# A change to a kernel

A Trainium2 kernel in raw Bass. Each change is traced through the code before it is run; then its result is given, and at the end why.

## The inputs

From the reference program:

~~~python
D_MODEL = 1024
BATCH = 1
SEQ = 256
DEPTH = 2
GRID_W = 64
CTX_LEN = 256
N_MIXERS = 2
N_A = (DEPTH + 1) // 2
N_B = DEPTH // 2
D_MIX = D_MODEL
CHUNK = 128
CM_GROUPS = 8
CM_GROUP_DIM = D_MIX // CM_GROUPS
SSM_GROUP = 16
SSM_GROUPS = D_MIX // SSM_GROUP
SSM_STATE = 64
PEER_HEADS = 8
PEER_KEYS = 128
PEER_EXPERTS = PEER_KEYS * PEER_KEYS
PEER_TOPK = 16
PEER_DKEY = 512
PEER_DHALF = PEER_DKEY // 2
PEER_BLOCK = 128
N_MOD = 6
EPS = 1e-6
CHUNK_2 = 64
QBLOCK = 128
N_A_2 = DEPTH // 2
N_B_2 = DEPTH - N_A_2
FOX_HEADS = 16
FOX_HEAD_DIM = 64
FOX_WIDTH = FOX_HEADS * FOX_HEAD_DIM
MLA_HEADS = 16
MLA_NOPE = 128
MLA_ROPE = 64
MLA_V = 128
KV_LORA = 256
Q_LORA = 768
ROPE_THETA = 10000.0
D_FF = 2816
CONV_W = 3
_drawn_inputs = setup_inputs
def setup_inputs(seed=0):
    out = dict(first_inputs(seed))
    for name, value in second_inputs(seed + 1).items():
        if name != "x":
            out[name + "_2"] = value
    return out
def setup_inputs(seed=0):
    import zlib
    import numpy as np
    out = dict(_drawn_inputs(seed))
    spreads = {}
    factors = {'ctx': 8.0,
     'c_ctx': 8.0,
     'ada_b': 2.832,
     'norm1_g': 7.885,
     'norm2_g': 8.0,
     'final_g': 2.759,
     'cm_ln_g': 8.0,
     'cm_ln_b': 8.0,
     'cm_b_s': 8.0,
     'ssm_lam_re': 8.0,
     'ssm_lam_im': 3.269,
     'ssm_log_step': 4.484,
     'ssm_b_re': 4.671,
     'ssm_b_im': 4.797,
     'ssm_c_re': 4.796,
     'ssm_c_im': 4.724,
     'peer_w_q': 3.276,
     'peer_keys': 3.295,
     'peer_u': 3.658,
     'peer_v': 3.252,
     'fox_norm_2': 8.0,
     'kv_in_norm_2': 8.0,
     'kv_norm_2': 8.0,
     'mla_norm_2': 8.0,
     'q_norm_2': 8.0,
     'ffn_norm_2': 4.926,
     'ffn_conv_b_2': 8.0,
     'final_norm_2': 2.839}
    for name, (base, spread) in spreads.items():
        noise = np.random.default_rng([zlib.crc32(name.encode()), seed]).standard_normal(out[name].shape)
        drawn = base * np.exp(spread * noise) if base else spread * noise
        out[name] = __import__('jax').numpy.asarray(drawn.astype(out[name].dtype))
    for name, factor in factors.items():
        out[name] = (out[name] * factor).astype(out[name].dtype)
    return out
~~~

## The kernel

This version passes the check below. Parts that the changes do not touch are left out, as marked.

~~~python
import math
from contextlib import ExitStack
import numpy as np
import concourse.bass as bass
from concourse import mybir
ALU = mybir.AluOpType
ACT = mybir.ActivationFunctionType
F32 = mybir.dt.float32
U32 = mybir.dt.uint32
F22 = mybir.dt.float32r
HIGH = 0xFFFFF000
AX_X = mybir.AxisListType.X
ds = bass.ds
P = 128
D = 1024
KT = D // P
SEQ = 256
TOK = 2 * SEQ
# ... lines 19 to 21 left out
GRID_W = 64
BLK = 2048
COLS = BLK // KT
SLOTS = 4
HEADS, KEYS, TOPK, DHALF = 8, 128, 16, 256
EXPERTS = KEYS * KEYS
RING = 8
GROUPS, GDIM, STATE = 64, 16, 64
# ... lines 30 to 32 left out
CG = 8
FOX_H, FOX_D = 16, 64
# ... lines 35 to 46 left out
C_ID, C_TRI, C_FOX, C_MLA, C_COS, C_SIN, C_IOTA = 0, 128, 512, 896, 1280, 1536, 1792
# ... lines 48 to 50 left out
    def __init__(self, sem, credit=0):
        self.sem, self.total, self.credit = sem, credit, credit
    def plan(self, n):
        base = self.total
        self.total += n
        return base
class Chain:
    def __init__(self, sem):
        self.sem, self.n, self.it, self.per = sem, 0, None, 0
    def link(self, eng, ins):
        self.n += 1
        ins.then_inc(self.sem, 1)
        eng.wait_ge(self.sem, self.n if self.it is None else self.it * self.per + self.n)
# ... lines 64 to 70 left out
    def __init__(self, sync=None, pe=None, act=None, dve=None, pool=None):
        self.sync, self.pe, self.act, self.dve, self.pool = sync, pe, act, dve, pool
def program(nc, t):
    with ExitStack() as ctx:
# ... lines 75 to 86 left out
        HT = sb("HT", [P, KT, TOK])
        W = sb("W", [P, SLOTS, BLK])
        CON = sb("CON", [P, C_ALL])
        SM = sb("SM", [P, 512])
# ... lines 91 to 97 left out
        PS = ctx.enter_context(nc.psum_tensor("PS", [P, 8, 512], F32))
# ... lines 99 to 103 left out
        lag_scr = dram("lag_scr", [GDIM, GROUPS // CG, 2 * T8, CG * GDIM])
# ... lines 105 to 115 left out
        IDENT = CON[:, C_ID:C_ID + P]
# ... lines 117 to 121 left out
        w_full = [sem(f"w_full{s}") for s in range(SLOTS)]
        w_used = [sem(f"w_used{s}") for s in range(SLOTS)]
        uses = [0] * SLOTS
        sums_taken = Signal(sem("sums_taken"), 64)
        x_ready = Signal(sem("x_ready"))
# ... lines 127 to 130 left out
        n_turned = Signal(sem("n_turned"))
        n_ht = Signal(sem("n_ht"))
# ... lines 133 to 136 left out
        v, a, g, pe, sp = nc.vector, nc.scalar, nc.gpsimd, nc.tensor, nc.sync
# ... lines 138 to 142 left out
        def load(slot, n, src, cols=BLK):
            sp.wait_ge(w_used[slot], n + 1)
            sp.dma_start(W[:, slot, 0:cols], src).then_inc(w_full[slot], 16)
# ... lines 146 to 154 left out
        def norm(src, tbs, gain=None, mod=None, dst=None, width=D, junk=None, out_ht=True, ht_off=0, grow=None, keep=False,
                 singly=False, to_ht=True):
# ... lines 157 to 325 left out
        def add_gated(gate_of, ntb, tmp, cols=COLS):
# ... lines 327 to 341 left out
        CTX_TB, X_TB = (2, 3), (0, 1)
        FILL = 24320
        SHIFT, SCALE, NGAIN = (view(FILL + i * D, D) for i in range(3))
# ... lines 345 to 348 left out
        G2C, G2X = view(22272, D), view(23296, D)
# ... lines 350 to 354 left out
        def drain(gen):
            for _ in gen:
                pass
        def use(slot):
            uses[slot] += 1
            return uses[slot] - 1
        ada_saved = Signal(sem("ada_saved"), 2)
# ... lines 362 to 366 left out
        class Rows:
            def __init__(self, n):
# ... lines 369 to 376 left out
            def load(self, j):
                load(self.slot_of[j], self.n[j], t["ada_w"][self.layer * 24 + self.grp * 8 + j])
# ... lines 379 to 396 left out
            def add_bias(self):
                v.wait_ge(bias_in.sem, 96 if self.n_th >= 4 else 64)
                if self.n_th >= 4:
                    v.wait_ge(mod_stored.sem, 64 * (self.n_th - 3))
                v.wait_ge(w_used[self.slot_of[7]], self.n[7] + 2)
                v.tensor_tensor(self.stage.rearrange("p (a e) -> p a e", a=2), PS[0:ADA_LANES, self.bank, :].rearrange("p (a e) -> p a e", a=2),
                                self.bias, ALU.add).then_inc(self.saved.sem, 1)
            def store(self):
                a.wait_ge(self.saved.sem, self.kept + 1)
                if self.stored:
                    a.wait_ge(mod_stored.sem, self.stored)
                to = mod_scr[self.layer, :, self.grp * 2 * D:(self.grp + 1) * 2 * D].rearrange("w (j c e) -> w j c e", j=8, c=4)
# ... lines 409 to 422 stand in the diff
                rows_ = mod_scr[self.layer, self.who, first:first + 2 * D]
                eng.dma_start(AR[:, FILL:FILL + 2 * D], row(rows_)).then_inc(self.rows_in.sem, 16)
                eng.dma_start(NGAIN, row(t["norm2_g" if self.which else "norm1_g"][self.layer])).then_inc(self.rows_in.sem, 16)
            def stats(self, which=(0, 1)):
                yield from until("act", self.row0)
                for i in which:
                    tb = self.tbs[i]
                    a.wait_ge(*self.ready[i])
                    a.activation(H[:, tb, :], XA[:, tb, :], ACT.Square, accum_out=SUMSQ[:, i:i + 1]).then_inc(n_sumsq.sem, 1)
                    yield from until("act", self.row0 + i + 1)
            def roots(self, which=(0, 1)):
                yield from until("act", self.row0 + 7)
                for i in which:
                    a.wait_ge(n_var.sem, self.va + i + 1)
                    a.activation(STD[:, i:i + 1], VAR[:, i:i + 1], ACT.Sqrt).then_inc(n_std.sem, 1)
            def turned(self, which=(0, 1)):
                for b in range(2 * which[0], 2 * which[-1] + 2):
                    yield from until("act", self.row0 + 19 + 2 * b)
                    i, q = divmod(b, 2)
# ... lines 442 to 458 stand in the diff
                    v.wait_ge(n_std.sem, self.sd + i + 1)
                    dve.link(v, v.reciprocal(RSTD[:, i:i + 1], STD[:, i:i + 1]))
                    dve.link(v, v.scalar_tensor_tensor(H[:, tb, :], XA[:, tb, :], RSTD[:, i:i + 1], SCALE, ALU.mult, ALU.mult))
                    yield from until("dve", self.row0 + 11 + 2 * i)
                    v.tensor_tensor(H[:, tb, :], H[:, tb, :], SHIFT, ALU.add).then_inc(n_h.sem, 1)
            def pe(self, which=(0, 1)):
                for b in range(2 * which[0], 2 * which[-1] + 2):
# ... lines 466 to 472 stand in the diff
                    mm.then_inc(n_turned.sem, 1)
        sum_done, var_done, v_done, mix_done, mixed, added = (Signal(sem("cm_" + n)) for n in ("sum", "var", "v", "spatial", "mixed", "added"))
        class Mixer:
            MEAN, NMEAN, VARV, STDV, RV = (SM[:, 24 + 4 * i:28 + 4 * i] for i in range(5))
            IN, OUT = 1.8, 2.0
            def __init__(self, tbs, banks, ht_at, row0=0, ln=None):
# ... lines 479 to 635 left out
            def dve_out(self, b):
# ... lines 637 to 640 left out
                cols = slice(b * COLS, (b + 1) * COLS)
# ... lines 642 to 649 left out
        NCH = GROUPS // CG
        A8R = SM[:, 64:192].rearrange("p (r g) -> p r g", r=2)
        A8S = SM[:, 192:320].rearrange("p (r g) -> p r g", r=2)
        class Matrices:
            def __init__(self):
# ... lines 655 to 684 left out
            N_K = T8 * 16
            def load(self, eng):
                for dst, name in ((self.LR[:, 0], "ssm_lr"), (self.LI[:, 0], "ssm_li"), (self.LOGS[:, 0], "ssm_ls"), (self.BR, "ssm_br"),
                                  (self.BI, "ssm_bi"), (self.CR, "ssm_cr"), (self.CI, "ssm_ci")):
                    eng.dma_start(dst, t[name]).then_inc(self.par_in, 16)
# ... lines 690 to 698 left out
            def act_turned(self, c, half):
                a.wait_ge(self.mt_sums, 2 * c + half + 1)
# ... lines 701 to 711 stand in the diff
                a.wait_ge(self.mout_done, c + 1)
# ... lines 713 to 733 stand in the diff
                    for r in range(2):
                        mm = pe.matmul(PS[:, 4, i * 2 * GDIM:(i + 1) * 2 * GDIM], MIN[:, r, i, :], CST[:, r, i, :],
                                       start=(r == 0), stop=(r == 1))
                mm.then_inc(self.k_sums, 1)
            @staticmethod
            def link(ins):
                dve.link(v, ins)
# ... lines 741 to 812 left out
            def dve(self):
# ... lines 814 to 821 left out
                for c in range(NCH):
                    MIN, CST, MOUT = self.MIN[c % 2], self.CST[c % 2], self.MOUT[c % 2]
# ... lines 824 to 827 left out
                    for d in range(2):
                        half, cols = slice(d * STATE, (d + 1) * STATE), slice(d * GDIM, (d + 1) * GDIM)
# ... lines 830 to 850 left out
        u_used, v_used = Signal(sem("u_used")), Signal(sem("v_used"), RING)
        key_in = [sem(f"key_in{s}") for s in range(2)]
        q_saved, q_sums = Signal(sem("q_saved"), 2), Signal(sem("q_sums"))
        s_sums, s_saved = Signal(sem("s_sums")), Signal(sem("s_saved"))
        ids_ready, top_shift, exp_done = Signal(sem("ids_ready")), Signal(sem("top_shift")), Signal(sem("exp_done"))
# ... lines 856 to 861 left out
        qw_full, qw_used = ([sem(f"query_{n}{p}") for p in range(3)] for n in ("full", "used"))
        class Peer:
            UV = view(0, RING, 2 * D)
            KEY = view(16384, 2, 4, KEYS)
            QT = view(17408, 4, 2 * P)
            S = view(18432, 2, 2, KEYS)
# ... lines 868 to 870 left out
            HP = P // 2
# ... lines 872 to 882 left out
            ACTV = SM[:, 308:340].rearrange("p (t k) -> p t k", t=2)
            GELU = SM[:, 372:404].rearrange("p (t k) -> p t k", t=2)
# ... lines 885 to 892 stand in the diff
                self.rb = ring_use[0]
# ... lines 894 to 902 stand in the diff
                self.gd, self.wr, self.dr = gelu_done.plan(self.rows), w_ready.plan(self.rows), diag_ready.plan(self.rows)
# ... lines 904 to 907 left out
            def first_tb(self, s):
                return self.streams[s // HEADS][0][0]
            def load_key(self, s):
                if s > 1:
                    sp.wait_ge(s_sums.sem, self.sm + s - 1)
                elif self.sm:
                    sp.wait_ge(s_sums.sem, self.sm)
                sp.dma_start(self.KEY[:, s % 2], t["peer_keys"][self.layer, :, s % HEADS].rearrange("p a b k -> p (a b) k")
# ... lines 916 to 922 stand in the diff
                    sp.wait_ge(qw_used[p], 2 * n - 1 + half)
# ... lines 924 to 936 stand in the diff
                        self.load_query(s, half)
                for s in range(2):
                    self.load_key(s)
                sp.wait_ge(n_h.sem, norm2d.h_at)
# ... lines 941 to 952 left out
                for s in range(self.heads - 3, self.heads):
                    for half in range(2):
                        sp.wait_ge(*self.query_used(s, half))
            def sync(self, fill):
                for s in range(3):
# ... lines 958 to 963 stand in the diff
                        next(fill, None)
                        if s + 3 < self.heads:
                            if i == 1:
                                self.load_key(s + 3)
                            if i in (self.Q_ROWS // 2 + 2, self.Q_ROWS + 1):
# ... lines 969 to 974 stand in the diff
                    if j % 2 == 0:
                        pe.wait_ge(*self.query_full(s, j // 2))
                    pe.wait_ge(q_saved.sem, self.qs + 4 * s + j - 1)
                    weights = self.query_weights(s, j // 2)
# ... lines 979 to 984 left out
            def scores(self, s):
                pe.wait_ge(key_in[s % 2], (self.kb + s // 2 + 1) * 16)
                pe.wait_ge(q_saved.sem, self.qs + 4 * s + 4)
                if self.sv + s:
                    pe.wait_ge(s_saved.sem, self.sv + s)
                for j in range(2):
                    for half in range(2):
                        for c in range(2):
                            mm = pe.matmul(PS[:, 2, (2 * j + half) * KEYS:(2 * j + half + 1) * KEYS],
# ... lines 994 to 1006 stand in the diff
                    s, i = divmod(r, 2 * TOPK)
                    now["pe"] = r
                    if i == 0 and s + 2 < self.heads:
                        if (s + 2) % HEADS == 0:
                            pe.wait_ge(sums_taken.sem, self.ht_at[(s + 2) // HEADS])
# ... lines 1012 to 1030 left out
                drain(fill)
            def save_query(self, s, j):
                if j % 2:
# ... lines 1034 to 1059 stand in the diff
                    for k in range(TOPK):
                        r = u * TOPK + k
# ... lines 1062 to 1104 left out
                yield
            def choose(self, u):
# ... lines 1107 to 1113 stand in the diff
                dve.link(v, v.tensor_tensor(self.CAND.rearrange("p (a b) -> p a b", a=TOPK),
                                            TV[:, 0, :].unsqueeze(2).to_broadcast([P, TOPK, TOPK]),
# ... lines 1116 to 1139 left out
            def add_rows(self, u):
# ... lines 1141 to 1146 left out
                for i in range(2):
                    for c in range(2):
                        out, here, cols = slice(i * self.HP, (i + 1) * self.HP), slice(c * self.HP, (c + 1) * self.HP), slice(c * 512, (c + 1) * 512)
                        one = v.tensor_tensor(self.YG[out, cols], PS[here, 4 + (u % 2) * 2 + i, :], gate[here, cols], ALU.mult)
                dve.link(v, one)
                v.tensor_tensor(XA[:, tb, :], XA[:, tb, :], self.YG, ALU.add).then_inc(y_taken.sem, 1)
# ... lines 1153 to 1161 stand in the diff
                self.gates(0)
                for u in range(self.units):
                    if u % (2 * HEADS) == 0:
                        v.wait_ge(n_h.sem, self.streams[u // (2 * HEADS)][2])
# ... lines 1166 to 1195 left out
        class Ends:
            GAINS = [view(FILL + i * D, D) for i in range(2)]
            JUNK = view(FILL + 2 * D, D)
            def __init__(self, row0):
                self.row0 = row0
                self.xr = x_ready.total - 2
                self.ss, self.va, self.sd, self.hh = n_sumsq.plan(4), n_var.plan(4), n_std.plan(4), n_h.plan(4)
                self.tu, self.ht = n_turned.plan(4), n_ht.plan(4)
            def load(self):
                for one, gain in zip(self.GAINS, (t["final_g"], t["fox_norm"])):
                    sp.dma_start(one, row(gain)).then_inc(ends_in, 16)
# ... lines 1207 to 1364 left out
            def act_turned(self, c):
                a.wait_ge(ut_sums.sem, self.us + c + 1)
                if c and self.who:
                    a.wait_ge(v_sums.sem, self.vs + c)
                a.copy(self.ut(c), PS[:, self.turn_banks[c % len(self.turn_banks)], 0:CG * XB].rearrange("p (g k) -> p g k", g=CG)
                       ).then_inc(ut_saved.sem, 1)
# ... lines 1371 to 1397 left out
            def dve(self):
                for c in range(NCH):
                    yield from until("dve", self.chunk_row + c * self.CHUNK + 8)
                    self.dve_backward(c)
# ... lines 1402 to 1408 left out
            def __init__(self, states, row0):
                self.states, self.row0 = states, row0
                self.si = step_in.plan(16)
            def load(self):
                sp.dma_start(AR[:, FILL + 4352:FILL + 4608], step_scr).then_inc(step_in.sem, 16)
# ... lines 1414 to 1432 left out
            def __init__(self, row0):
                self.row0 = row0
# ... lines 1435 to 1471 left out
        G1X, TMP, SG = view(27392, D), view(28416, 2, COLS), view(28928, 2, COLS)
        in_sums, scan, placed = sem("ssm_in_sums"), sem("ssm_scan"), sem("ssm_placed")
        slo_in, dt_in = ([sem(f"ssm_{n}{u}") for u in range(3)] for n in ("slo_in", "lags_in"))
        y_sums, y_saved, yt_sums, sg_done = (sem("ssm_" + n) for n in ("y_sums", "y_saved", "y_turned", "sigmoid"))
# ... lines 1476 to 1491 left out
            def act_keep(self, c):
                a.wait_ge(state_sums, c + 1)
                if c >= 2:
                    a.wait_ge(v_sums.sem, self.vs + c - 1)
                a.copy(STATES_T[c % 2], PS[:, self.SUM_BANKS[c % 2], :].rearrange("p (i x) -> p i x", i=2)).then_inc(state_kept, 1)
# ... lines 1497 to 1541 left out
        class Outputs:
            NW, N_D, STEPS = 8, T8 * 16, 4
            def __init__(self, states):
                self.states = states
                self.n_out = [use(s) for _ in range(2) for s in range(4)]
                self.st = sums_taken.plan(NCH + 2 * self.NW)
                self.si = step_in.plan(16)
                self.gi = gate_in.plan(16)
# ... lines 1550 to 1613 left out
            def pe_turn(self, c):
                pe.wait_ge(y_saved, c + 1)
                if c >= 2:
                    pe.wait_ge(sums_taken.sem, self.st + c - 1)
                for s in range(T8):
                    mm = pe.transpose(PS[:, 4 + c % 2, s * XB:(s + 1) * XB], YC[c % 2][:, s, :], IDENT[0:XB, 0:XB])
                mm.then_inc(yt_sums, 1)
# ... lines 1621 to 1626 left out
            def sums(self, n, tb):
                return PS[:, self.bank(n, tb), tb * COLS:(tb + 1) * COLS]
            def pe_project(self):
                pe.wait_ge(sums_taken.sem, self.st + NCH)
                last = [(n, tb) for tb in range(2) for n in range(self.NW - 2, self.NW)]
                for n, tb in [(n, tb) for n in range(self.NW - 2) for tb in range(2)] + last:
# ... lines 1633 to 1639 left out
                    if tb:
                        mm.then_inc(w_used[s], 1)
                    elif n == self.NW - 1:
                        mm.then_inc(in_sums, 1)
            def act_project(self):
                for n in range(1, self.NW - 2, 2):
# ... lines 1646 to 1659 stand in the diff
                dve.link(v, v.tensor_tensor(x, self.sums(n - 1, tb), SG[:, tb, :], ALU.mult))
                dve.link(v, v.tensor_tensor(x, x, G1X[:, cols], ALU.mult))
# ... lines 1662 to 1674 left out
        prep = Matrices()
        bs_in = sem("cm_bias_in")
        cond_in, cond_done, con_in, ctx_in, x_in = (sem(n) for n in ("cond_in", "cond_done", "consts_in", "ctx_in", "x_in"))
        ada = [Rows(n) for n in range(6)]
        norm1c = Norm(0, 0, CTX_TB, (0, 1), (ctx_in, 16))
# ... lines 1680 to 1685 stand in the diff
        norm1x = Norm(0, 0, X_TB, (3,), (x_ready.sem, pos_ready), row0=0)
        mixx = Mixer(X_TB, (3,), norm1x.ht_at, row0=26)
# ... lines 1688 to 1694 stand in the diff
        statec = States(CTX_TB, (3,), (3,), (3,), [CTX_SLM], [CTX_UC], [CTX_UCG], lambda c: CTX_UT,
                        lambda c: [(16 * i, 16 * i + 16, CTX_V[i][:, :, :, c * CG:(c + 1) * CG]) for i in range(2)],
# ... lines 1697 to 1700 left out
        normd = Norm(1, 0, X_TB, (4, 5), [(x_ready.sem, x1_ready + 1), (x_ready.sem, x1_ready + 2)])
        statex = XStates(X_TB, (0, 1, 2, 3), (2, 3), (0, 1), X_SLM, X_UC, X_UCG, lambda c: UTL[:, c * CG:(c + 1) * CG, :],
# ... lines 1703 to 1711 stand in the diff
            sp.wait_ge(mod_stored.sem, 384)
            sp.dma_start(XA[:, 0:2, :], t["x"].rearrange("(t p) d -> p t d", p=P)).then_inc(x_in, 16)
            sp.wait_ge(prep.k_out, NCH * prep.N_K)
            sp.dma_start(H[:, 0:2, :], t["pos"].rearrange("(t p) d -> p t d", p=P)).then_inc(x_in, 16)
            sp.wait_ge(n_h.sem, norm2c.h_at)
# ... lines 1717 to 1805 left out
        def first_sync():
# ... lines 1807 to 1842 left out
            for b in range(1, 4):
                mixc.load_out(b)
                for at in (2 * b + 4, 2 * b + 5):
                    ada[4 + at // 8].load(at % 8)
# ... lines 1847 to 1852 stand in the diff
            sp.wait_ge(x_ready.sem, x1_ready + 2)
            sp.dma_start(SM[:, 64:64 + 4 * GROUPS], step_scr).then_inc(step_in.sem, 16)
# ... lines 1855 to 1880 left out
        def first_pe():
# ... lines 1882 to 1894 left out
            drain(ada[4].pe(blocks=range(2, 4)))
            prep.pe(5)
            drain(ada[4].pe(blocks=range(4, 6)))
            for b in range(4):
# ... lines 1899 to 1911 stand in the diff
            peer0.pe(fill_pe(), rest_of_matrices)
# ... lines 1913 to 1925 left out
            for c in range(1, NCH):
                outs.pe_out(c)
# ... lines 1928 to 1935 stand in the diff
            a.activation(CS, SM[:, 24:24 + 2 * KT].rearrange("p (k c) -> p k c", c=2), ACT.Silu).then_inc(cond_done, 1)
            prep.act_functions()
            drain(norm1c.stats())
            drain(norm1c.roots())
# ... lines 1940 to 1942 left out
            def matrices(c):
                for half in range(2):
                    prep.act_turned(c, half)
                prep.act_store(c)
# ... lines 1947 to 1966 left out
            matrices(5)
            for b in range(4):
# ... lines 1969 to 1981 stand in the diff
            a.wait_ge(prep.mout_out, 7 * 16)
            peer0.act(fill_act(), rest_of_matrices, first_block_norm())
            drain(normd.turned((0,)))
            drain(normd.stats((1,)))
# ... lines 1986 to 2002 left out
            for c in range(1, NCH):
                if c == 2:
                    outs.act_place(1, 0)
                if c == 3:
                    for q in range(1, 4):
                        outs.act_place(1, q)
                outs.act_save(c)
# ... lines 2010 to 2021 stand in the diff
                v.memset(PS[:, bank, :], 0.0).then_inc(ada_saved.sem, 1)
            prep.dve_arguments()
            drain(norm1c.variances())
# ... lines 2025 to 2027 left out
            matrices = prep.dve()
# ... lines 2029 to 2043 left out
            drain(mixc.dve_mix())
# ... lines 2045 to 2063 stand in the diff
                statex.dve_backward(c)
            def backward_of(j):
                if j % 7 == 0:
                    statex.dve_backward(NCH // 2 + j // 7 - 1)
# ... lines 2068 to 2077 stand in the diff
            g.dma_start(BS, t["cm_bs"]).then_inc(bs_in, 16)
            g.dma_start(CTX_LN, row(t["cm_ln"])).then_inc(bs_in, 16)
# ... lines 2080 to 2084 left out
            g.wait_ge(sums_taken.sem, mixc.tk + 16)
            norm2c.load(g)
# ... lines 2087 to 2093 stand in the diff
        PIECES = ((0, P), (P, 3 * P))
        SCORES = 3 * P
        att_sums, neg_ready, pv_sums = (sem("att_" + n) for n in ("sums", "negmax", "pv_sums"))
        s_taken, att_exp, pt_sums, pt_saved, o_taken = (primed("att_" + n) for n in ("s_taken", "exp", "turned", "pt_saved", "o_taken"))
        def fox(ht_at):
# ... lines 2099 to 2121 left out
            st = sums_taken.total - 8
# ... lines 2123 to 2309 left out
            def __init__(self, layer, tmp, turned_at):
                self.layer, self.tmp, self.turned_at = layer, tmp, turned_at
# ... lines 2312 to 2323 left out
            def act(self):
                for b in range(self.PIECES):
                    a.wait_ge(rows_masked, self.PIECES * self.layer + b + 1)
                    a.copy(self.place(0, b), self.tmp[:, b, :].rearrange("p (k t) -> p k t", k=4)).then_inc(n_ht.sem, 1)
# ... lines 2328 to 2361 left out
                def act():
                    for s in range(2):
                        save_high(s, 0)
                @staticmethod
                def dve():
                    v.wait_ge(first_in, 32 * (layer + 1))
                    for s in range(2):
                        split_block(s, 0)
# ... lines 2370 to 2787 left out
    rows = np.repeat(np.arange(SEQ // GRID_W, dtype=np.float32), GRID_W)
    cols = np.tile(np.arange(GRID_W, dtype=np.float32), SEQ // GRID_W)
# ... lines 2790 to 2823 left out
    both = lambda x: x[0].transpose(0, 2, 1).reshape(P, GROUPS)
# ... lines 2825 to 2835 left out
    half = ROPE // 2
# ... lines 2837 to 2865 left out
~~~

## The check

Each version is built for the chip and then run in the instruction-level simulator with its race detector on. The run must end, and the outputs must be finite and agree with the reference within bounds. A version can fail by a data race, a semaphore race, a deadlock, NaN or inf, wrong values, a read of memory that it has not written, or a refusal by the build. The simulator fills memory that was never written with NaN and refuses most reads of bytes that still belong to an earlier tile.

## Change 1, to the kernel above

~~~diff
--- before.py
+++ after.py
@@ -409,14 +409,15 @@
                 for c in range(4):
                     a.dma_start(to[:, :, c], self.stage[32 * c:32 * c + 2, :].rearrange("w (j e) -> w j e", j=8)).then_inc(mod_stored.sem, 16)
         class Norm:
-            def __init__(self, layer, which, tbs, banks, ready, row0=0):
+            def __init__(self, layer, which, tbs, banks, ready, row0=0, taken=sums_taken):
+                self.taken = taken
                 self.ready = ready if isinstance(ready, list) else [ready, ready]
                 self.layer, self.which, self.tbs, self.banks, self.row0 = layer, which, tbs, banks, row0
                 self.who = 1 if tbs == CTX_TB else 0
                 self.rows_in = c_rows_in if (layer, tbs) == (0, CTX_TB) else load_in
                 self.li = self.rows_in.plan(32)
                 self.ss, self.va, self.sd, self.hh = n_sumsq.plan(2), n_var.plan(2), n_std.plan(2), n_h.plan(2)
-                self.tu, self.tk = n_turned.plan(4), sums_taken.plan(4)
+                self.tu, self.tk = n_turned.plan(4), taken.plan(4)
                 self.ht_at, self.h_at = self.tk + 4, self.hh + 2
             def load(self, eng):
                 first = self.which * 3 * D
@@ -442,17 +443,19 @@
                     at = self.tbs[i] * P
                     a.wait_ge(n_turned.sem, self.tu + b + 1)
                     a.copy(HT[:, 4 * q:4 * q + 4, at:at + P],
-                           PS[:, self.banks[b % len(self.banks)], :].rearrange("p (k t) -> p k t", k=4)).then_inc(sums_taken.sem, 1)
+                           PS[:, self.banks[b % len(self.banks)], :].rearrange("p (k t) -> p k t", k=4)).then_inc(self.taken.sem, 1)
             def variances(self, which=(0, 1)):
                 for i in which:
                     yield from until("dve", self.row0 + 3)
                     v.wait_ge(n_sumsq.sem, self.ss + i + 1)
                     v.tensor_scalar(VAR[:, i:i + 1], SUMSQ[:, i:i + 1], 1.0 / D, EPS, ALU.mult, ALU.add).then_inc(n_var.sem, 1)
-            def apply(self, which=(0, 1)):
-                if 0 in which:
+            def scales(self):
+                v.wait_ge(self.rows_in.sem, self.li + 32)
+                dve.link(v, v.scalar_tensor_tensor(SCALE, SCALE, 1.0, NGAIN, ALU.add, ALU.mult))
+            def apply(self, which=(0, 1), scaled=False):
+                if 0 in which and not scaled:
                     yield from until("dve", self.row0 + 9)
-                    v.wait_ge(self.rows_in.sem, self.li + 32)
-                    dve.link(v, v.scalar_tensor_tensor(SCALE, SCALE, 1.0, NGAIN, ALU.add, ALU.mult))
+                    self.scales()
                 for i in which:
                     tb = self.tbs[i]
                     yield from until("dve", self.row0 + 10 + 2 * i)
@@ -466,7 +469,8 @@
                     yield from until("pe", self.row0 + 18 + 2 * b)
                     i, q = divmod(b, 2)
                     pe.wait_ge(n_h.sem, self.hh + i + 1)
-                    pe.wait_ge(sums_taken.sem, self.tk + b + 1 - len(self.banks))
+                    if b >= len(self.banks) or self.taken is sums_taken:
+                        pe.wait_ge(self.taken.sem, self.tk + b + 1 - len(self.banks))
                     for k in range(4):
                         mm = pe.transpose(PS[:, self.banks[b % len(self.banks)], k * P:(k + 1) * P],
                                           H[:, self.tbs[i], (4 * q + k) * P:(4 * q + k + 1) * P], IDENT)
@@ -701,11 +705,12 @@
                 if c:
                     a.wait_ge(self.mt_out, c * 32)
                 a.copy(self.MT[half].rearrange("p (b g) x -> p b (g x)", b=2), PS[:, 2:4, :]).then_inc(self.mt_saved, 1)
-            def act_store(self, c):
+            def act_keep(self, c):
                 a.wait_ge(self.k_sums, c + 1)
                 if c:
                     a.wait_ge(self.k_out, c * self.N_K)
                 a.copy(self.KS.rearrange("p d g x -> p g d x"), PS[:, 4, 0:2 * P].rearrange("p (g d x) -> p g d x", g=CG, d=2)).then_inc(self.k_saved, 1)
+            def act_states(self, c):
                 a.wait_ge(self.mt_saved, 2 * c + 2)
                 for half in range(2):
                     a.dma_start(min_scr[c, :, half * D:(half + 1) * D], self.MT[half].rearrange("p g x -> p (g x)")).then_inc(self.mt_out, 16)
@@ -713,21 +718,32 @@
                 if c:
                     a.wait_ge(self.mout_out, c * 16)
                 a.dma_start(mout_scr[c], self.MOUT[c % 2].rearrange("p r g x -> p (r g x)")).then_inc(self.mout_out, 16)
-                a.wait_ge(self.k_saved, c + 1)
+            def store_lags(self, eng, c):
+                eng.wait_ge(self.k_saved, c + 1)
                 for s in range(T8):
                     step = T8 - 1 if s else 2 * T8 - 1
-                    a.dma_start(lag_scr[:, c, s:s + step + 1:step], self.KS[s * GDIM:(s + 1) * GDIM].rearrange("p d g x -> p d (g x)")
+                    eng.dma_start(lag_scr[:, c, s:s + step + 1:step], self.KS[s * GDIM:(s + 1) * GDIM].rearrange("p d g x -> p d (g x)")
                                 ).then_inc(self.k_out, 16)
+            def act_store(self, c):
+                self.act_keep(c)
+                self.act_states(c)
+                self.store_lags(a, c)
             def pe(self, c):
+                for half in range(2):
+                    self.pe_turn(c, half)
+                self.pe_lags(c)
+            def pe_turn(self, c, half):
+                MIN = self.MIN[c % 2]
+                pe.wait_ge(self.min_done, c + 1)
+                if c + half:
+                    pe.wait_ge(self.mt_saved, 2 * c + half)
+                for b in range(CG):
+                    i, r = (half * CG + b) // 2, b % 2
+                    mm = pe.transpose(PS[:, 2 + b // 4, (b % 4) * P:(b % 4 + 1) * P], MIN[:, r, i, :], IDENT)
+                mm.then_inc(self.mt_sums, 1)
+            def pe_lags(self, c):
                 MIN, CST = self.MIN[c % 2], self.CST[c % 2]
                 pe.wait_ge(self.min_done, c + 1)
-                for half in range(2):
-                    if c + half:
-                        pe.wait_ge(self.mt_saved, 2 * c + half)
-                    for b in range(CG):
-                        i, r = (half * CG + b) // 2, b % 2
-                        mm = pe.transpose(PS[:, 2 + b // 4, (b % 4) * P:(b % 4 + 1) * P], MIN[:, r, i, :], IDENT)
-                    mm.then_inc(self.mt_sums, 1)
                 if c:
                     pe.wait_ge(self.k_saved, c)
                 for i in range(CG):
@@ -885,8 +901,8 @@
             GATE = SM[:, 436:468].rearrange("p (t k) -> p t k", t=2)
             WGT = SM[:, 340:372].rearrange("p (t k) -> p t k", t=2)
             Q_ROWS, SCORE_ROW, LEAD, DIAG_LEAD = 26, 29, 2, 1
-            def __init__(self, layer, streams, ht_at):
-                self.layer, self.streams, self.ht_at = layer, streams, ht_at
+            def __init__(self, layer, streams, ht_at, taken=sums_taken, n_first=None):
+                self.layer, self.streams, self.ht_at, self.taken = layer, streams, ht_at, taken
                 self.heads = HEADS * len(streams)
                 self.units = 2 * self.heads
                 self.rows = self.units * TOPK
@@ -894,9 +910,10 @@
                 ring_use[0] += self.rows // RING
                 self.kb = key_use[0]
                 key_use[0] += self.heads // 2
-                self.n_q = [(use(0), use(1)) for _ in range(self.heads)] if layer == 0 else None
+                self.n_q = [n_first] + [(use(0), use(1)) for _ in range(self.heads - 1)] if layer == 0 else None
                 self.w_at = list(uses)
                 self.uu, self.vu = u_used.plan(self.rows), v_used.plan(self.rows)
+                self.hs, self.hq = q_saved.plan(5), q_sums.plan(5)
                 self.qs, self.qm = q_saved.plan(4 * self.heads), q_sums.plan(2 * self.heads)
                 self.sm, self.sv = s_sums.plan(self.heads), s_saved.plan(self.heads)
                 self.ir, self.tsh, self.ed = ids_ready.plan(self.units), top_shift.plan(self.units), exp_done.plan(self.units)
@@ -916,7 +933,7 @@
                              ).then_inc(key_in[s % 2], 16)
             def load_query(self, s, half):
                 if self.layer == 0:
-                    load(half, self.n_q[s][half], t[f"peer_w_q{self.layer}"][(s % HEADS) * 2 + half])
+                    load(self.query_slot(s, half), self.n_q[s][half], t[f"peer_w_q{self.layer}"][(s % HEADS) * 2 + half])
                     return
                 p, n = s % 3, s // 3
                 if n:
@@ -924,13 +941,17 @@
                 elif p < 2:
                     sp.wait_ge(w_used[2 * p + half], self.w_at[2 * p + half] + 1)
                 sp.dma_start(self.query_weights(s, half), t[f"peer_w_q{self.layer}"][2 * s + half]).then_inc(qw_full[p], 16)
+            def query_slot(self, s, half):
+                return half if s else 2 + half
             def query_weights(self, s, half):
-                p = s % 3 if self.layer else 0
+                if self.layer == 0:
+                    return W[:, self.query_slot(s, half), :]
+                p = s % 3
                 return W[:, 2 * p + half, :] if p < 2 else (H if half else XA)[:, 2:4, :].rearrange("p t d -> p (t d)")
             def query_full(self, s, half):
-                return (qw_full[s % 3], (s // 3 + 1) * 32) if self.layer else (w_full[half], (self.n_q[s][half] + 1) * 16)
+                return (qw_full[s % 3], (s // 3 + 1) * 32) if self.layer else (w_full[self.query_slot(s, half)], (self.n_q[s][half] + 1) * 16)
             def query_used(self, s, half):
-                return (qw_used[s % 3], s // 3 * 2 + half + 1) if self.layer else (w_used[half], self.n_q[s][half] + 2)
+                return (qw_used[s % 3], s // 3 * 2 + half + 1) if self.layer else (w_used[self.query_slot(s, half)], self.n_q[s][half] + 2)
             def sync_ahead(self):
                 for s in (2, 0, 1):
                     for half in range(2):
@@ -958,6 +979,8 @@
                     self.load_key(s)
                     for half in range(2):
                         self.load_query(s, half)
+                    if s < 2:
+                        prep.store_lags(sp, NCH - 2 + s)
                 for s in range(self.heads):
                     for i in range(2 * TOPK):
                         now["sp"] = s * 2 * TOPK + i
@@ -969,6 +992,35 @@
                                 self.load_query(s + 3, int(i > self.Q_ROWS))
                 now["sp"] = DONE
                 drain(fill)
+            def first_queries(self, tb):
+                pe.wait_ge(self.taken.sem, self.ht_at[0] - 2 + 2 * tb)
+                first = self.first_tb(0) * P + tb * P
+                for j in range(4):
+                    if j % 2 == 0:
+                        pe.wait_ge(*self.query_full(0, j // 2))
+                    pe.wait_ge(q_saved.sem, (self.qs if tb else self.hs) + j - 1)
+                    weights = self.query_weights(0, j // 2)
+                    for k in range(KT):
+                        mm = pe.matmul(PS[:, j % 2, tb * P:(tb + 1) * P], weights[:, k * COLS + (j % 2) * P:k * COLS + (j % 2 + 1) * P],
+                                       HT[:, k, first:first + P], start=(k == 0), stop=(k == KT - 1))
+                    if tb:
+                        mm.then_inc(self.query_used(0, j // 2)[0] if j % 2 else q_sums.sem, 1)
+                    else:
+                        mm.then_inc(q_sums.sem, 1)
+            def first_scores(self, tb):
+                pe.wait_ge(key_in[0], (self.kb + 1) * 16)
+                if tb:
+                    pe.wait_ge(q_saved.sem, self.qs + 4)
+                else:
+                    pe.wait_ge(q_saved.sem, self.hs + 4)
+                    if self.sv:
+                        pe.wait_ge(s_saved.sem, self.sv)
+                for half in range(2):
+                    for c in range(2):
+                        mm = pe.matmul(PS[:, 2, (2 * tb + half) * KEYS:(2 * tb + half + 1) * KEYS],
+                                       self.QT[:, half * 2 + c, tb * P:(tb + 1) * P], self.KEY[:, 0, half * 2 + c, :],
+                                       start=(c == 0), stop=(c == 1))
+                mm.then_inc(s_sums.sem if tb else q_sums.sem, 1)
             def queries(self, s):
                 first = self.first_tb(s) * P
                 for j in range(4):
@@ -994,13 +1046,14 @@
                                            self.QT[:, half * 2 + c, j * P:(j + 1) * P], self.KEY[:, s % 2, half * 2 + c, :],
                                            start=(c == 0), stop=(c == 1))
                 mm.then_inc(s_sums.sem, 1)
-            def pe(self, fill, after_first=None):
-                pe.wait_ge(sums_taken.sem, self.ht_at[0])
-                for s in range(2):
-                    drain(self.queries(s))
-                    self.scores(s)
-                    if after_first and s == 0:
+            def pe(self, fill, after_first):
+                for tb in range(2):
+                    self.first_queries(tb)
+                    self.first_scores(tb)
+                    if tb == 0:
                         after_first()
+                drain(self.queries(1))
+                self.scores(1)
                 left = iter(())
                 for r in range(self.rows):
                     u, k = divmod(r, TOPK)
@@ -1034,26 +1087,40 @@
                     a.wait_ge(*self.query_used(s, j // 2))
                 else:
                     a.wait_ge(q_sums.sem, self.qm + 2 * s + j // 2 + 1)
-                a.copy(self.QT[:, j, :], PS[:, j % 2, 0:2 * P]).then_inc(q_saved.sem, 1)
+                cols = slice(0 if s else P, 2 * P)
+                a.copy(self.QT[:, j, cols], PS[:, j % 2, cols]).then_inc(q_saved.sem, 1)
+            def save_first_query(self, j):
+                a.wait_ge(q_sums.sem, self.hq + j + 1)
+                a.copy(self.QT[:, j, 0:P], PS[:, j % 2, 0:P]).then_inc(q_saved.sem, 1)
+            def save_first_scores(self):
+                a.wait_ge(q_sums.sem, self.hq + 5)
+                if self.ir:
+                    a.wait_ge(ids_ready.sem, self.ir)
+                a.copy(self.S[:, 0].rearrange("p h k -> p (h k)"), PS[:, 2, 0:2 * KEYS]).then_inc(q_saved.sem, 1)
             def save_scores(self, s):
                 a.wait_ge(s_sums.sem, self.sm + s + 1)
                 if self.ir + 2 * s:
                     a.wait_ge(ids_ready.sem, self.ir + 2 * s)
-                a.copy(self.S.rearrange("p t h k -> p (t h k)"), PS[:, 2, :]).then_inc(s_saved.sem, 1)
+                if s == 0:
+                    a.copy(self.S[:, 1].rearrange("p h k -> p (h k)"), PS[:, 2, 2 * KEYS:4 * KEYS]).then_inc(s_saved.sem, 1)
+                else:
+                    a.copy(self.S.rearrange("p t h k -> p (t h k)"), PS[:, 2, :]).then_inc(s_saved.sem, 1)
             def exps(self, u):
                 j = u % 2
                 a.wait_ge(top_shift.sem, self.tsh + u + 1)
                 a.activation(self.EX[:, j, :], self.TS[:, j, :], ACT.Exp, bias=self.NTOP[:, j:j + 1],
                              accum_out=self.SUM[:, j:j + 1]).then_inc(exp_done.sem, 1)
-            def act(self, fill, after_first=None, tail=iter(())):
+            def act(self, fill, after_first, tail=iter(())):
+                for j in range(4):
+                    self.save_first_query(j)
+                self.save_first_scores()
+                after_first()
                 for s in range(2):
                     for j in range(4):
                         self.save_query(s, j)
                         if s and j % 2:
                             self.exps(j // 2)
                     self.save_scores(s)
-                    if after_first and s == 0:
-                        after_first()
                 saves = {-(-self.Q_ROWS * (j + 1) * KT // (4 * KT)) + 2: j for j in range(4)}
                 for u in range(self.units):
                     a.wait_ge(gate_ready.sem, self.gr + u + 1)
@@ -1107,7 +1174,10 @@
                 s, j = divmod(u, 2)
                 TV, TI, S, S2, TS, TC, TABU, TAB, OH, K12 = (self.TV, self.TI, self.S, self.S2, self.TS, self.TC, self.TABU, self.TAB,
                                                              self.OH, self.K12)
-                v.wait_ge(s_saved.sem, self.sv + s + 1)
+                if u:
+                    v.wait_ge(s_saved.sem, self.sv + s + 1)
+                else:
+                    v.wait_ge(q_saved.sem, self.hs + 5)
                 yield from self.best16([TV[:, 0, :], TV[:, 1, :]], [TI[:, 0, :], TI[:, 1, :]], [S[:, j, 0, :], S[:, j, 1, :]],
                             [S2[:, 0, :], S2[:, 1, :]])
                 v.tensor_copy(self.IXF, TI)
@@ -1153,9 +1223,11 @@
                 if u % (2 * HEADS) >= 2 * HEADS - 2:
                     v.wait_ge(y_taken.sem, self.yt + u + 1)
                     v.memset(SM[:, 500:501], 0.0).then_inc(x_ready.sem, 1)
-            def dve(self, fill, tail=iter(())):
+            def dve(self, fill, tail=iter(()), after_first=None):
                 for u in range(2):
                     drain(self.choose(u))
+                    if after_first and u == 0:
+                        after_first()
                 for i in range(2):
                     half = slice(i * self.HP, (i + 1) * self.HP)
                     dve.link(v, v.tensor_copy(self.EYES[half], IDENT[half, half]))
@@ -1646,14 +1718,14 @@
                     a.wait_ge(w_used[n % 4], self.n_out[n] + 2)
                     a.wait_ge(sums_taken.sem, self.st + NCH + 4 * (n // 2))
                     a.activation(SG, PS[:, n % 4, :].rearrange("p (t c) -> p t c", t=2), ACT.Sigmoid).then_inc(sg_done, 1)
+            def act_last(self, tb):
                 n = self.NW - 1
-                a.wait_ge(sums_taken.sem, self.st + NCH + 4 * (n // 2))
-                for tb in range(2):
-                    if tb:
-                        a.wait_ge(w_used[n % 4], self.n_out[n] + 2)
-                    else:
-                        a.wait_ge(in_sums, 3)
-                    a.activation(SG[:, tb, :], self.sums(n, tb), ACT.Sigmoid).then_inc(sg_done, 1)
+                if tb:
+                    a.wait_ge(w_used[n % 4], self.n_out[n] + 2)
+                else:
+                    a.wait_ge(sums_taken.sem, self.st + NCH + 4 * (n // 2))
+                    a.wait_ge(in_sums, 3)
+                a.activation(SG[:, tb, :], self.sums(n, tb), ACT.Sigmoid).then_inc(sg_done, 1)
             def dve_gated(self, n, tb):
                 cols = slice(n // 2 * COLS, (n // 2 + 1) * COLS)
                 dst, x = XA[:, tb, cols], TMP[:, tb, :]
@@ -1680,6 +1752,7 @@
         CTX_LN = AR[:, 16384:16384 + 2 * D]
         mixc = Mixer(CTX_TB, (0, 1), norm1c.ht_at, ln=CTX_LN)
         mixc_ready = x_ready.plan(1) + 1
+        first_query = (use(2), use(3))
         norm2c = Norm(0, 1, CTX_TB, (0, 1), (x_ready.sem, mixc_ready))
         g2c_at = (c_g2_in.sem, c_g2_in.plan(16) + 16)
         pos_ready = x_ready.plan(1) + 1
@@ -1688,7 +1761,8 @@
         mixx_ready = x_ready.plan(1) + 1
         norm2x = Norm(0, 1, X_TB, (3,), (x_ready.sem, mixx_ready), row0=mixx.end + 1)
         g2x_at = (g2_in.sem, g2_in.plan(16) + 16)
-        peer0 = Peer(0, [(CTX_TB, G2C, norm2c.h_at, g2c_at), (X_TB, G2X, norm2x.h_at, g2x_at)], [norm2c.ht_at, norm2x.ht_at])
+        peer0 = Peer(0, [(CTX_TB, G2C, norm2c.h_at, g2c_at), (X_TB, G2X, norm2x.h_at, g2x_at)], [norm2c.ht_at, norm2x.ht_at],
+                     n_first=first_query)
         HALF_ROWS = 2 * HEADS * TOPK
         ctx_ready = x_ready.plan(2) + 2
         normc = Norm(1, 0, CTX_TB, (3,), (x_ready.sem, ctx_ready), row0=HALF_ROWS + 6)
@@ -1703,9 +1777,10 @@
                          lambda c: [(0, XB, VX[c * 2 // NCH][:, 1:XB + 1, :, c * CG % HALF:c * CG % HALF + CG])], normd.ht_at)
         outs = Outputs(statex)
         x2_ready = x_ready.plan(2)
-        norm2d = Norm(1, 1, X_TB, (6, 7, 0, 1), [(x_ready.sem, x2_ready + 1), (x_ready.sem, x2_ready + 2)])
+        norm2d = Norm(1, 1, X_TB, (6, 7, 0, 1), [(x_ready.sem, x2_ready + 1), (x_ready.sem, x2_ready + 2)],
+                      taken=n_ht)
         g2d_at = (g2_in.sem, g2_in.plan(16) + 16)
-        peer1 = Peer(1, [(X_TB, G2X, norm2d.h_at, g2d_at)], [norm2d.ht_at])
+        peer1 = Peer(1, [(X_TB, G2X, norm2d.h_at, g2d_at)], [norm2d.ht_at], taken=n_ht)
         x_ready.plan(2)
         ends = Ends(2 * HEADS * TOPK - TOPK + 5)
         def fill_sync():
@@ -1847,6 +1922,7 @@
             for b in range(4, 8):
                 ada[5].load(b)
             peer0.sync(fill_sync())
+            sp.wait_ge(u_used.sem, peer0.uu + peer0.rows - 2)
             for b in range(4):
                 statex.load_in(b)
             sp.wait_ge(lag_out, 16)
@@ -1899,13 +1975,15 @@
                 drain(mixc.pe_out(b))
                 at = (2 * b + 6) % 8
                 drain(ada[4 if b == 0 else 5].pe(blocks=range(at, at + 2)))
-            prep.pe(6)
-            drain(ada[5].pe(blocks=range(6, 8)))
+            prep.pe_turn(6, 0)
+            prep.pe_lags(6)
+            prep.pe_turn(6, 1)
             drain(norm2c.pe())
-            pe.wait_ge(ada_saved.sem, ada[5].kept + 1)
             def rest_of_matrices():
-                pe.wait_ge(s_saved.sem, 1)
+                pe.wait_ge(q_saved.sem, peer0.hs + 5)
                 prep.pe(7)
+                drain(ada[5].pe(blocks=range(6, 8)))
+                pe.wait_ge(ada_saved.sem, ada[5].kept + 1)
                 pe.wait_ge(prep.mt_saved, 2 * NCH)
                 pe.wait_ge(prep.k_saved, NCH)
             pe.wait_ge(prep.mt_saved, 2 * 7)
@@ -1928,8 +2006,8 @@
                 outs.pe_turn(c - 1)
             outs.pe_turn(NCH - 1)
             outs.pe_project()
-            drain(norm2d.pe())
-            peer1.pe(ends.pe(0))
+            drain(norm2d.pe((0,)))
+            peer1.pe(ends.pe(0), lambda: drain(norm2d.pe((1,))))
             drain(ends.pe(1))
         def first_act():
             a.wait_ge(cond_in, 16)
@@ -1969,13 +2047,20 @@
                 drain(mixc.act_out(b))
                 if b == 2:
                     ada[4].store()
-            drain(norm2c.stats())
-            drain(norm2c.roots())
-            matrices(6)
+            a.activation(SM[:, 503:504], IDENT[:, 0:1], ACT.Sqrt)
+            for i in range(2):
+                drain(norm2c.stats((i,)))
+                drain(norm2c.roots((i,)))
+                prep.act_turned(6, i)
+            prep.act_keep(6)
+            prep.act_states(6)
             drain(norm2c.turned())
-            ada[5].store()
             def rest_of_matrices():
-                matrices(7)
+                for half in range(2):
+                    prep.act_turned(7, half)
+                prep.act_states(7)
+                prep.act_keep(7)
+                ada[5].store()
             def first_block_norm():
                 yield from normd.stats((0,))
                 yield from normd.roots((0,))
@@ -2010,12 +2095,15 @@
                 outs.act_gelu(c - 1)
             outs.act_gelu(NCH - 1)
             outs.act_project()
+            outs.act_last(0)
+            a.activation(SM[:, 503:504], IDENT[:, 0:1], ACT.Sqrt)
             drain(norm2d.stats((0,)))
             drain(norm2d.roots((0,)))
+            outs.act_last(1)
+            drain(norm2d.turned((0,)))
             drain(norm2d.stats((1,)))
             drain(norm2d.roots((1,)))
-            drain(norm2d.turned())
-            peer1.act(ends.act(0))
+            peer1.act(ends.act(0), lambda: drain(norm2d.turned((1,))))
             drain(ends.act(1))
         def first_dve():
             for bank in (6, 7):
@@ -2045,19 +2133,21 @@
             some(10)
             for b in range(4):
                 some(3)
+                if b == 3:
+                    norm2c.scales()
                 drain(mixc.dve_out(b))
                 if b == 1:
                     ada[4].add_bias()
             mixc.dve_mark()
-            drain(norm2c.variances())
-            drain(norm2c.apply())
-            ada[5].add_bias()
+            for i in range(2):
+                drain(norm2c.variances((i,)))
+                drain(norm2c.apply((i,), True))
             drain(matrices)
             v.wait_ge(prep.a8_out, 16)
             def first_block_norm():
                 yield from normd.variances((0,))
                 yield from normd.apply((0,))
-            peer0.dve(fill_dve(), first_block_norm())
+            peer0.dve(fill_dve(), first_block_norm(), ada[5].add_bias)
             drain(normd.variances((1,)))
             drain(normd.apply((1,)))
             for c in range(NCH // 2):
@@ -2068,10 +2158,11 @@
             outs.dve_scan(0, backward_of)
             outs.dve_scan(1)
             outs.dve_project()
+            norm2d.scales()
             for tb in range(2):
                 outs.dve_last(tb)
                 drain(norm2d.variances((tb,)))
-                drain(norm2d.apply((tb,)))
+                drain(norm2d.apply((tb,), True))
             peer1.dve(ends.dve(0))
             drain(ends.dve(1))
         def first_pool():
@@ -2087,7 +2178,6 @@
             g.dma_start(G2C, row(mod_scr[0, 1, 5 * D:6 * D])).then_inc(c_g2_in.sem, 16)
             g.wait_ge(prep.mout_out, NCH * 16)
             g.wait_ge(prep.mt_out, NCH * 32)
-            g.wait_ge(prep.k_out, NCH * prep.N_K)
             peer0.pool()
             peer1.pool()
         first_block = Stage(sync=first_sync, pe=first_pe, act=first_act, dve=first_dve, pool=first_pool)
~~~

### Trace

1. Hunks in order.
- Norm: new `taken` signal, `tk = taken.plan(4)`.
- `turned` increments `self.taken`; SCALE work splits into `scales()`; PE's bank wait becomes conditional.
- Matrices: `act_store` splits into keep/states/`store_lags(eng)`; `pe` splits into `pe_turn` (banks 2, 3) and `pe_lags` (bank 4).
- Peer init: `taken`, `n_first`, five extra counts `hs`/`hq` on `q_saved`/`q_sums`.
- Layer 0's first query uses W slots 2, 3; SP issues the lag stores of chunks 6, 7.
- `first_queries`/`first_scores` per token block: banks 0, 1, 2, HT, QT, KEY.
- ACT saves half QT and half S; `choose(0)` waits on `q_saved`; `add_bias` runs after it.
- Outputs: `act_last(tb)` split out.
- `first_query` plan; norm2d and peer1 on `n_ht`.
- SP gets a `u_used` wait.
- Engine streams reordered: ada[5] blocks 6, 7 and its bias go into peer0; norm2c and norm2d are split by block; dummy Sqrt into SM column 503; Pool's `k_out` wait removed.

2. New counts. `first_queries(0)` gives `q_sums` four increments and `first_scores(0)` one, matching `q_sums.plan(5)`. ACT's four `save_first_query` and one `save_first_scores` match `q_saved.plan(5)`. For tb=1, even j increments `q_sums` and odd j `query_used`; `save_query(0, j)` waits on exactly those. `s_sums` and `s_saved` keep one per head. Counts agree.

3. Halves of QT and S. Does `first_scores(1)` write bank 2 while ACT reads its first half? It waits for `qs + 4 = hs + 9`, and ACT's save of the first half is increment `hs + 5`. Does tb=1 of the queries hit unsaved tb=0 results? At j=0 it waits `qs - 1 = hs + 4`: all four saves. At j=1 it waits `hs + 5`. `choose(0)` reads `S[:, 0]` after `hs + 5`; `choose(1)` reads `S[:, 1]` after `s_saved`. Closed.

4. Lag stores on SP. `store_lags(sp, 6)` waits `k_saved >= 7`, given by `act_keep(6)`, which waited `k_out >= 6 * N_K`. So all Activation-queue stores have landed before SP adds to `k_out`. `act_keep(7)` waits `7 * N_K`, the SP stores of chunk 6. The two queues never have increments in flight together. Closed.

5. Slots and cycles in peer0. Can PE wait for the first query while SP waits on ada[5] blocks 6, 7? Only if those blocks use slots 2 or 3; `slot_of` is left out. PE's `rest_of_matrices` waits `ada_saved`, given by DVE after `choose(0)`, which needs only `q_saved hs + 5`, already waited by PE. No cycle in the printed lines.

6. Norm2c on ACT and DVE. DVE's `variances((1,))` waits ACT's `stats((1,))`, now behind `act_turned(6, 0)`, which needs `pe_turn(6, 0)` and `min_done >= 7`. If DVE makes chunk 6 only in `drain(matrices)`, this would be a cycle. The lines that fix the yields per chunk are left out, so nothing is concluded.

7. PE from norm2c into peer0. norm2c has banks (0, 1). Let tk be its base on `sums_taken`. The waits are `self.tk + b + 1 - len(self.banks)`:
- b=0, bank 0: tk-1.
- b=1, bank 1: tk.
- b=2, bank 0: tk+1.
- b=3, bank 1: tk+2.
After `drain(norm2c.pe())` PE has therefore observed tk+2 at most. Banks 0 and 1 then hold the transposes for token block 1, which ACT must still copy as increments tk+3 (b=2) and tk+4 (b=3):
`a.copy(HT[:, 4 * q:4 * q + 4, at:at + P], PS[:, self.banks[b % len(self.banks)], :]...)`.

8. What PE does next. After `pe.wait_ge(prep.mt_saved, 2 * 7)` comes `peer0.pe`, now opening with `first_queries(0)`. Its wait is `pe.wait_ge(self.taken.sem, self.ht_at[0] - 2 + 2 * tb)`. With `ht_at = tk + 4` and tb=0, that is tk+2. It covers the HT columns it reads: b=0 and b=1 are token block 0. But it then writes `PS[:, j % 2, tb * P:(tb + 1) * P]`: bank 0, columns 0:128, for j=0, and bank 1 for j=1. Is there another wait that places ACT's copy of b=2 before this?

9. Each remaining wait:
- `query_full(0, 0)` is `w_full[2]`, set by an SP load; the load waits on `w_used[2]`, an earlier PE use of the slot.
- `q_saved >= hs + j - 1` is hs-1 for j=0 and hs for j=1, both counts from before any save of this peer.
- `mt_saved >= 14` comes from `act_turned(6, 1)`, which ACT issues before `drain(norm2c.turned())`.
None follows the copies for b=2 or b=3. At j=2 `q_saved >= hs + 1` does follow them, through ACT's order, but that is after banks 0 and 1 have both been written. The removed opening wait was `pe.wait_ge(sums_taken.sem, self.ht_at[0])`, tk+4, which had also protected the banks. The old code also waited `ada_saved` there.

10. Effect. PE writes bank 0 with `start=(k == 0)` while ACT reads all 512 columns of bank 0 for b=2, unordered, and likewise bank 1 for b=3. The Trainium skill's PSUM page states that hardware does not arbitrate a TensorE write against a ScalarE read in one bank and quadrant; it raises `PSUM_COLLISION`. All 128 partitions are involved. PE's b=3 transposes already wait for tk+2, so the new wait adds no delay after them; ACT's copy for b=2 then covers 512 columns, and overlap is likely. Even without overlap, nothing orders the pair, and columns 0:128 of the transposed block could be lost.

11. Same place in layer 1. norm2d's banks are (6, 7, 0, 1). `norm2d.pe((0,))` fills 6 and 7 only, so `first_queries(0)` does not overwrite those transposes in banks 0 and 1. `norm2d.pe((1,))` writes 0 and 1 after `first_scores(0)` waited `hs + 4`, all query saves. `first_queries(1)` waits tk+4. That part is sound. Whether `dve_last(1)` still reads one of banks 0 to 2 then depends on `bank(n, tb)`, left out. The dummy Sqrt reads IDENT and writes a single column from ACT; no printed line uses column 503 otherwise.

12. Weighing. The possible cycle of step 6 and the bank question of step 11 rest on unseen lines. The missing order in steps 7 to 9 is in printed lines and holds on every schedule: the scheme that suits four banks was applied to norm2c with two. The forecast is a data race, a PSUM bank conflict between PE's first query matmuls of layer 0 and ACT's copies of norm2c's second token block.

Verdict before the run: it fails with a data race (chance of passing: 5 in 100).

### Result

The version failed with a data race.

~~~text
PsumBankConflict: PSUM bank conflict (core 0): PE WRITE(PS) and the earlier Activation READ(PS) both use PSUM bank 0, partitions 0-31, and nothing orders them: the earlier instruction is Activation instruction #157 and engine PE is only synchronized with Activation instructions through #156.
Prior Instruction I-12210 : ACT TensorCopy wait:S[n_turned]>=11 out=[dt.float32@HT_set+384:[[4096, 128], [512, 4], [1, 128]]] in=[dt.float32@PS_set:[[4096, 128], [1, 512]]]  update:S[sums_taken]++1
Current Instruction I-3012 :  PE Matmult wait:S[q_saved]>=1 out=[dt.float32@PS_set:[[4096, 128], [1, 128]]] in=[dt.float32@HT_set+256:[[4096, 128], [1, 128]], dt.float32@W_set+4096:[[8192, 128], [1, 128]]] start_tensor_calc=True stop_tensor_calc=False tile_size=(128, 128) tile_position=(0, 0) 
~~~

## Trying a fix

Steps 7 to 9 found this fault. ACT's wait `n_turned>=11` belongs to norm2c's b=2 copy, instruction #157, reading bank 0. PE's `q_saved>=1` is `hs - 1` at j=0, writing bank 0 from slot 2. PE is ordered only through #156, the b=1 copy at tk+2.

~~~diff
--- before.py
+++ after.py
@@ -999,4 +999,6 @@
                     if j % 2 == 0:
                         pe.wait_ge(*self.query_full(0, j // 2))
+                    if self.layer == 0 and tb == 0 and j < 2:
+                        pe.wait_ge(self.taken.sem, self.ht_at[0] - 1 + j)
                     pe.wait_ge(q_saved.sem, (self.qs if tb else self.hs) + j - 1)
                     weights = self.query_weights(0, j // 2)
~~~

In layer 0, j=0 now waits for tk+3, the copy that empties bank 0, and j=1 for tk+4, which empties bank 1. ACT makes both copies before `peer0.act`, and their transposes precede the queries on PE, so no cycle arises and no count changes. Layer 1 keeps its wait, since its second-block transposes come later. The risk is a fault hidden until now: the slots of ada[5], the removed `k_out` wait on Pool, or the left-out banks of the outputs. Chance of passing: 72 in 100.

The patched version failed with a data race.

~~~text
RaceCondition: Single-core race (core 0)
WRITE(AR) without proper synchronization with prior op READ(AR) which is PE instruction #2005, but this WRITE is only synchronized with PE instructions through #2004. The current op is SDMA packets on SWDGE queue 0 (qPoolDynamic) engines 0,1,2,3,4,5,6,7,8,9,10,11,12,13,14,15 (#12 on engine 0).
Prior Instruction I-3079 :  PE Matmult wait:S[ssm_lags_saved]>=7 out=[dt.float32@PS_set+2048:[[4096, 128], [1, 32]]] in=[dt.float32@AR_set+8704:[[30208, 128], [1, 32]], dt.float32@AR_set+13440:[[30208, 128], [1, 128]]] start_tensor_calc=True stop_tensor_calc=False tile_size=(128, 128) tile_position=(0, 0) 
[cut]
~~~

### A second try, on top of the first

The first try's fault is gone; the bank conflict had hidden this one. The earlier op, PE #2005, waits `ssm_lags_saved>=7`, as `pe_lags(7)` does. Its output at PS+2048 is bank 4, 32 columns wide, and it reads AR+8704 and AR+13440. Both lie in Peer's `UV` ring, AR columns 0 to 16383, which fits the write on qPoolDynamic. PE is known only through #2004. Pool still waits for `mout_out` and `mt_out`, but chunk 7's matrix stores need only its transposes, and `pe(7)` issues `pe_lags(7)` after them. The change removed Pool's wait `k_out >= NCH * prep.N_K`. That count follows `pe_lags(7)` through `k_sums`, `act_keep(7)`, `k_saved` and `store_lags(sp, 7)`. Waiting on `k_sums` would cover PE alone; `k_out` also covers the stores' reads of KS, whose place is left out. The message's end is cut.

~~~diff
--- before.py
+++ after.py
@@ -2181,4 +2181,5 @@
             g.wait_ge(prep.mout_out, NCH * 16)
             g.wait_ge(prep.mt_out, NCH * 32)
+            g.wait_ge(prep.k_out, NCH * prep.N_K)
             peer0.pool()
             peer1.pool()
~~~

The restored wait orders Pool's first ring write after every lag matmul and lag store. No cycle is visible: SP issues the stores of chunks 6 and 7 before its main loop, and in the printed lines the PE and ACT work before them needs nothing that Pool issues after this wait. The total is still NCH times N_K, whichever queue adds it. The remaining risk is a later hidden fault, chiefly layer 1's split norm2d and the outputs' left-out banks. Chance of passing: 77 in 100.

The patched version passed the check.

The run confirms that both waits together pass; each message went after its own wait. The patched version was not run on a chip. Both faults are cured, but Pool also waits for the last lag stores, which gives back that removal. A wait for `k_sums >= NCH` would order the lag matmuls alone. Whether the lag stores' reads of KS must also come before the ring writes rests on where KS lies, which is left out. "Need only its transposes" is false for the MOUT store, which waits `a.wait_ge(self.mout_done, c + 1)`.

## Why change 1 failed

The deciding rule, on the Trainium skill's PSUM page and in the message, is that accesses of two engines to one bank and quadrant must be ordered. In the passing kernel `pe.wait_ge(sums_taken.sem, self.ht_at[0])`, tk+4, gave that order for both banks before any query.

The second fault has a rule of its own: a DMA may write SBUF only after every earlier reader of those bytes has finished, whichever engine reads them. Pool's wait on `prep.k_out` gave that order through a chain that begins after the lag matmuls of the last chunk. Change 1 removed it, and the waits that were left follow the transposes of that chunk but not its lag matmuls.

On a chip the run would go wrong if the accesses to the bank overlap: the page gives `PSUM_COLLISION` and wrong reads.

The trace in hindsight. The forecast was right for the first fault, which steps 7 to 9 decided.

Step 1 lists the removal of Pool's `k_out` wait, and no later step follows it. Step 4 closes the order between the two queues that raise `k_out`, but not what that count had held back on Pool. The second message shows this as a fault, one that the weighing in step 12 did not name.

Steps 5, 6 and 11 left doubts that rested on left-out lines (`slot_of`, the yields of the matrices, `bank(n, tb)`). The patched version keeps those parts of the change and passes, so in the simulator neither the cycles of steps 5 and 6 nor the bank conflict of step 11 occur. The remark in step 10 that overlap in time is likely was not run on a chip.

To carry over. When a full wait is split so that a consumer may start on the first half of the data, check separately that every PSUM bank that the consumer writes is still freed first, by this wait or by another order, by counting which bank each outstanding copy reads. When a wait is removed, list every reader that it had ordered, those behind a chain of other engines included, and find another order for each one whose bytes a later instruction overwrites.
